# A change to a kernel

A Trainium2 kernel in Tile. Each change is traced through the code before it is run; then its result is given, and at the end why.

## The inputs

From the reference program:

~~~python
D_MODEL = 1024
BATCH = 1
SEQ = 256
DEPTH = 2
HEAD_DIM = 64
HEADS_PER_GROUP = 8
DILATION_GROUPS = ((128, 1), (512, 4), (2048, 16))
N_GROUPS = len(DILATION_GROUPS)
N_ATTN_HEADS = N_GROUPS * HEADS_PER_GROUP
QKV_WIDTH = N_ATTN_HEADS * HEAD_DIM
ATTN_OUT = HEADS_PER_GROUP * HEAD_DIM
CONV_WIDTH = D_MODEL
CONV_K = 3
D_FF = ((8 * D_MODEL // 3) + 127) // 128 * 128
IN_WIDTH = 3 * QKV_WIDTH + 3 * CONV_WIDTH + 2 * D_MODEL
NUM_BUCKETS = 32
MAX_DISTANCE = 2048
BLOCK = 128
N_SUB = 3
EPS = 1e-6
NEG_INF = -1e30
DEPTH_2 = 1
CHUNK = 64
N_HEADS = 16
N_KV_HEADS = 4
WINDOW = 128
WINDOW_CHUNKS = WINDOW // CHUNK
N_BUCKETS = 32
MAX_DISTANCE_2 = 128
LRU_WIDTH = D_MODEL
LRU_BLOCKS = 16
LRU_BLOCK = LRU_WIDTH // LRU_BLOCKS
CONV_WIDTH_2 = 4
LRU_C = 8.0
D_FF_2 = 2816
RMS_EPS = 1e-6
Q_W = N_HEADS * HEAD_DIM
KV_W = N_KV_HEADS * HEAD_DIM
IN_W = Q_W + 2 * KV_W + 2 * LRU_WIDTH
N_BRANCHES = 2
NEG_INF_2 = -1e30
_drawn_inputs = setup_inputs
def setup_inputs(seed=0):
    out = dict(first_inputs(seed))
    for name, value in second_inputs(seed + 1).items():
        if name != "x":
            out[name + "_2"] = value
    return out
def setup_inputs(seed=0):
    import zlib
    import numpy as np
    out = dict(_drawn_inputs(seed))
    spreads = {}
    factors = {'rg_a_b_2': 4.374, 'attn_sinks_2': 8.0, 'ffn2_post_g_2': 3.552}
    for name, (base, spread) in spreads.items():
        noise = np.random.default_rng([zlib.crc32(name.encode()), seed]).standard_normal(out[name].shape)
        drawn = base * np.exp(spread * noise) if base else spread * noise
        out[name] = __import__('jax').numpy.asarray(drawn.astype(out[name].dtype))
    for name, factor in factors.items():
        out[name] = (out[name] * factor).astype(out[name].dtype)
    return out
~~~

## The kernel

This version passes the check below. Parts that the changes do not touch are left out, as marked.

~~~python
from contextlib import ExitStack
import concourse.bass as bass
import concourse.tile as tile
from concourse import mybir
from concourse._compat import with_exitstack
from concourse.masks import make_identity
F32 = mybir.dt.float32
F32R = mybir.dt.float32r
AF = mybir.ActivationFunctionType
ALU = mybir.AluOpType
AX = mybir.AxisListType
D = 1024
S = 256
DFF = 2816
# ... lines 15 to 24 stand in the diff
    ("ada_b", 144), ("norm_g", 48), ("final_g", 8), ("conv_w", 48),
    ("pre0", 8), ("pre1", 8), ("pre2", 8), ("post0", 8), ("post1", 8), ("post2", 8),
    ("conv_w_2", 32), ("conv_b_2", 8), ("rg_a_b", 8), ("rg_x_b", 8), ("lam", 8),
    ("b_gate", 16), ("sinks", 16),
]:
    PCOL[_name] = (_n, _n + _w)
    _n += _w
# ... lines 32 to 42 stand in the diff
        if p < 2:
# ... lines 44 to 86 stand in the diff
    nc = tc.nc
    ctx.enter_context(tc.manual_schedule())
    order = weight_order()
    one = ctx.enter_context(tc.tile_pool(name="one", bufs=1))
    rawp = ctx.enter_context(tc.tile_pool(name="rawp", bufs=NBUF_RAW))
    wp = ctx.enter_context(tc.tile_pool(name="wp", bufs=NBUF_W))
    tp = ctx.enter_context(tc.tile_pool(name="tp", bufs=2))
    dramp = ctx.enter_context(tc.tile_pool(name="dramp", bufs=1, space=bass.MemoryType.DRAM))
    psp = ctx.enter_context(tc.tile_pool(name="psp", bufs=8, space=bass.MemoryType.PSUM))
    uid = [0]
    def name(s):
        uid[0] += 1
        return f"{s}_{uid[0]}"
    def psum(label="x"):
        n = name(f"ps_{label}")
        return psp.tile([128, 512], F32, tag="ps", name=n)
    def temp(tag, cols=S, bufs=2, dt=F32):
        bufs = 6 if tag == "w" else bufs
        return tp.tile([128, cols], dt, tag=tag, name=name(tag), bufs=bufs)
    x = one.tile([128, 8, S], F32, tag="x", name="x")
    prm = one.tile([128, NPAR], F32, tag="prm", name="prm")
    cs = one.tile([128, D], F32, tag="cs", name="cs")
    modr = one.tile([128, 144], F32, tag="modr", name="modr")
    eff = one.tile([128, 144], F32, tag="eff", name="eff")
    ident = one.tile([128, 128], F32, tag="ident", name="ident")
    ones = one.tile([128, 128], F32, tag="ones", name="ones")
    epst = one.tile([128, 1], F32, tag="epst", name="epst")
    a6 = one.tile([128, 8], F32, tag="a6", name="a6")
    pg = one.tile([128, 24], F32, tag="pg", name="pg")
    spc = one.tile([128, 8], F32, tag="spc", name="spc")
    U = [one.tile([128, 3 + S], F32, tag=f"U{i}", name=f"U{i}") for i in range(3)]
    strips = dramp.tile([40, 384], F32, tag="strips", name="strips")
    def P(n, i=None, w=1):
        a, b = PCOL[n]
# ... lines 121 to 127 stand in the diff
    V, A = nc.vector, nc.scalar
    def f32(ap):
        return ap.bitcast(F32)
    def split(hi, lo, src):
        A.activation(hi, src, AF.Copy)
        V.tensor_tensor(lo, src, f32(hi), op=ALU.subtract)
    class Stream:
# ... lines 135 to 139 left out
                t = rawp.tile([128, 2048], F32, tag="raw", name=f"raw{self.dma}")
# ... lines 141 to 143 left out
        def prep(self):
            i = self.done
            src = self.raw[i // 2][:, (i % 2) * 1024:(i % 2 + 1) * 1024]
            key = order[i]
            if key[0] == "a":
# ... lines 149 to 156 stand in the diff
                split(hi, lo, src)
                self.ready[i] = (hi, lo)
            self.done += 1
# ... lines 160 to 187 stand in the diff
        if hooks:
            try:
                next(hooks[0])
            except StopIteration:
                hooks.pop(0)
    def drain_hooks():
        while hooks:
            run_hooks()
    held = {}
    def mm(key, nk, n, src, post=True):
        xh, xl, cols = src
        ps = psum("".join(map(str, key)) + f"n{n}")
        for k in range(nk):
            b = n * nk + k
            kk = key + (b // 8,)
            if b % 8 == 0 or kk not in held:
                held.clear()
                held[kk] = ws.next(kk)
            hi, lo = held[kk]
            w, wl = hi[:, b % 8], lo[:, b % 8]
            nc.tensor.matmul(ps[:, :cols], w, xh[:, k, :cols], start=k == 0, stop=False)
            nc.tensor.matmul(ps[:, :S], w, xl[:, k, :S], start=False, stop=False)
            nc.tensor.matmul(ps[:, :cols], wl, xh[:, k, :cols], start=False, stop=k == nk - 1)
        if post:
            run_hooks()
        return ps
    class Norm:
        pass
    cur = Norm()
    def rstd_of(acc, tag):
        ps = psum()
# ... lines 219 to 223 left out
        V.tensor_tensor(t, r0, r0, op=ALU.mult)
        V.scalar_tensor_tensor(t, t, -0.5, v, op0=ALU.mult, op1=ALU.mult)
        V.scalar_tensor_tensor(r, t, 1.5, r0, op0=ALU.add, op1=ALU.mult)
        return r
    def square_sum(acc, src, n, scale=None):
        if n == 0:
            A.activation(acc, src, AF.Square, **({} if scale is None else {"scale": scale}))
            return
# ... lines 232 to 254 stand in the diff
    def bc(r, n=2):
        return r[:, None, :].to_broadcast([128, n, S])
    def norm_chain():
        c = cur
        h2 = area("D0", 4096, F32R).rearrange("p (j k n) -> p j k n", j=2, n=S)
        c.HH, c.HL = h2[:, 0], h2[:, 1]
        if c.final is None:
            c.rstd = rstd_of(c.acc, "rstd")
        else:
# ... lines 264 to 271 left out
            V.tensor_scalar(v, a2, 1.0 / D, EPS, op0=ALU.mult, op1=ALU.add)
            V.tensor_tensor(t, r0, r0, op=ALU.mult)
            V.scalar_tensor_tensor(t, t, -0.5, v, op0=ALU.mult, op1=ALU.mult)
            V.scalar_tensor_tensor(r2, t, 1.5, r0, op0=ALU.add, op1=ALU.mult)
# ... lines 276 to 322 stand in the diff
            t = blocks(area(tag, n * S, F32R))
            st += [(t, k) for k in range(n)]
        class Act:
            def __init__(self, first):
                self.at = st[first:first + NF]
            def __getitem__(self, idx):
# ... lines 329 to 338 stand in the diff
            y, b = front(put, 2 * f + 1)
            if b is None:
                V.tensor_tensor(a, y, s, op=ALU.mult)
# ... lines 342 to 344 left out
        drain_hooks()
        src = (AH, AL, S)
# ... lines 347 to 355 left out
    def leave_second(gain, nxt):
        st = {}
# ... lines 358 to 390 left out
    def transposes(pairs, dst):
        for c in range(0, len(pairs), 4):
            part = pairs[c:c + 4]
# ... lines 394 to 401 left out
    def spread_sums(rb):
        ps = psum()
        for tb in range(2):
            nc.tensor.transpose(ps[:, tb * 128:(tb + 1) * 128], rb[:, tb].rearrange("p e d -> p (e d)"), ident)
        R = temp("R", S)
        A.activation(R, ps[:, :S], AF.Copy)
        return R
    def finish_heads(po, R, oh, ol):
        o = temp("w")
        pv = po.rearrange("p (tb e t) -> p e tb t", tb=2, e=2)
        for e in range(2):
            h = slice(64 * e, 64 * e + 64)
            V.tensor_tensor(reverse(o[h]), pv[h, e],
                            R[h].rearrange("p (tb t) -> p tb t", tb=2), op=ALU.mult)
# ... lines 416 to 429 stand in the diff
        f2 = area("D2", 3840)
# ... lines 431 to 453 stand in the diff
                ns = 128 * (tb + 1)
                pl = [psum() for _ in range(2 + tb)]
                outs = ([pl[0][:, :256], pl[0][:, 256:], pl[1][:, :256]] if tb == 0 else pl)
                for g in range(3):
                    q = slice(tb * 128, tb * 128 + 128)
                    ph, plo = KP[0][:, g, :, :ns], KP[1][:, g, :, :ns]
# ... lines 460 to 465 left out
                for g in range(3):
                    o = outs[g].rearrange("p (e s) -> p e s", e=2)
                    for e in range(2):
                        V.tensor_tensor_reduce(
# ... lines 470 to 477 stand in the diff
            yield
            transposes([LG1[:, e, g * 256 + b * 128:g * 256 + (b + 1) * 128]
                        for b in range(2) for g in range(3) for e in range(2)], PT1)
            R = spread_sums(rb)
# ... lines 482 to 488 left out
            for i in range(6):
                c = i * 256
# ... lines 491 to 519 stand in the diff
            t = temp("w")
            A.activation(t, pc[:, :S], AF.Copy)
            ph = mm(("in", l), 8, 52 + i, hs)
            V.tensor_tensor(u[:, 3:], ph[:, :S], t, op=ALU.mult)
            y = temp("w")
            w = [P("conv_w", (l * 3 + j) * 8 + i) for j in range(3)]
            V.tensor_scalar(y, u[:, 3:], w[2], None, op0=ALU.mult)
            V.scalar_tensor_tensor(y, u[:, 2:2 + S], w[1], y, op0=ALU.mult, op1=ALU.add)
            V.scalar_tensor_tensor(y, u[:, 1:1 + S], w[0], y, op0=ALU.mult, op1=ALU.add)
# ... lines 529 to 551 stand in the diff
        ps = [psum() for _ in range(2)]
        for half, key in enumerate(keys):
            hi, lo = (w.rearrange("p k n -> p (k n)").rearrange("p (k n) -> p k n", n=256) for w in ws.next(key))
            for b in range(2):
                c = slice(b * 128, b * 128 + 128)
                for k in range(4):
                    kk = half * 4 + k
                    o = ps[b][:, :256]
                    nc.tensor.matmul(o, cur.HH[:, kk, c], hi[:, k], start=kk == 0, stop=False)
                    nc.tensor.matmul(o, cur.HL[:, kk, c], hi[:, k], start=False, stop=False)
                    nc.tensor.matmul(o, cur.HH[:, kk, c], lo[:, k], start=False, stop=kk == 7)
            run_hooks()
# ... lines 564 to 577 stand in the diff
            return (i, 4 + i) if i < 4 else (4 + i, 8 + i)
# ... lines 579 to 596 stand in the diff
                V.tensor_copy(snk[:, e:e + 1], P("sinks", h))
            for tb in range(2):
                ns = 128 * (tb + 1)
                q = slice(tb * 128, tb * 128 + 128)
# ... lines 601 to 609 stand in the diff
                                           ALU.add, ALU.max, mx[:, e:e + 1])
                softmax_rows(lgs[tb], mx[:, :2], snk, tb, rb)
            if i + 2 < 8:
                load_bias(i + 2)
            yield
            yield
            transposes([lgs[0][:, e] for e in range(2)] + [lgs[1][:, e, :128] for e in range(2)], ptz[0])
            transposes([lgs[1][:, e, 128:] for e in range(2)], ptz[1])
            R = spread_sums(rb)
            yield
            po = psum()
            vc = slice(j * 128, j * 128 + 128)
            nc.tensor.matmul(po[:, :256], VV[:, 0, vc], ptz[0][:, :256], start=True, stop=True)
# ... lines 623 to 702 stand in the diff
                V.scalar_tensor_tensor(Rw[:, c], Rw[:, c], 1.0, dt, op0=ALU.add, op1=ALU.mult)
                V.scalar_tensor_tensor(XCt[:, c], Rw[:, c], 1.0, XCt[:, c], op0=ALU.add, op1=ALU.mult)
                yield
            A.activation(XCt, XCt, AF.Sqrt, scale=-1.0)
            A.activation(Gt, Gt, AF.Gelu_apprx_tanh)
            yield
            for m in range(0, 2048, 512):
                c = slice(m, m + 512)
                V.tensor_tensor(Iw[:, c], Iw[:, c], XCt[:, c], op=ALU.mult)
                for i in range(m // S, m // S + 2):
                    b = slice(i * S, i * S + S)
# ... lines 714 to 797 stand in the diff
            mixer1(l, lv)
        else:
            ffn(2 * l + s // 2, lv)
    ffn(4, leave_second(pg[:, 0:8], entries[7]))
# ... lines 802 to 813 left out
def _strips():
    import numpy as np
    onehot = np.zeros((128, 4, 384), np.float32)
    smask = np.zeros((8, 3, 384), np.float32)
# ... lines 818 to 821 left out
        onehot[_bucket_first(np.maximum(rel, 0)), g, i] = 1.0
# ... lines 823 to 825 left out
def pack(inp):
    import numpy as np
    order = weight_order()
# ... lines 829 to 836 left out
    mats = {}
# ... lines 838 to 848 left out
    mats["ao2",] = f["w_attn_out_2"][0][rows]
    for t, key in enumerate(order):
        dst = wts[t // 2, :, t % 2]
        kind = key[0]
# ... lines 853 to 858 stand in the diff
                w, c = f["w_in"][l], (24 + 4 * g + 2 * p) * 128
            else:
                w, c, half = in2, 1280, key[1]
# ... lines 862 to 879 left out
    par = np.zeros((128, NPAR), np.float32)
# ... lines 881 to 894 left out
    tabs = np.zeros((128, 4, 128), np.float32)
# ... lines 896 to 898 left out
    onehot, smask = _strips()
    xT = np.ascontiguousarray(f["x"][0].T.reshape(8, 128, S).transpose(1, 0, 2))
    return [wts.reshape(-1, 128, 2048), xT, np.ascontiguousarray(f["c"]), par, tabs, onehot, smask]
def kernel(**inputs):
# ... lines 903 to 908 left out
    args = [nc.dram_tensor(n, a.shape, F32, kind="ExternalInput").ap() for n, a in zip(names, packed)]
    args.append(nc.dram_tensor("out", (128, 8, S), F32, kind="ExternalOutput").ap())
# ... lines 911 to 915 left out
~~~

## The check

Each version is built for the chip and then run in the instruction-level simulator with its race detector on. The run must end, and the outputs must be finite and agree with the reference within bounds. A version can fail by a data race, a semaphore race, a deadlock, NaN or inf, wrong values, a read of memory that it has not written, or a refusal by the build. The simulator fills memory that was never written with NaN and refuses most reads of bytes that still belong to an earlier tile. Tile gives a tile its slot at its first write; tiles of one tag take their slots in the order in which the code first writes them, while other ready work may be reordered; a deadlock over slots is found when the kernel is built.

## Change 1, to the kernel above

~~~diff
--- before.py
+++ after.py
@@ -15,10 +15,10 @@
 NF = DFF // 128
 EPS = 1e-6
 NEG = -1e30
-NBUF_RAW = 4
+NBUF_RAW = 3
 NBUF_W = 5
 LEAD = NBUF_W - 1
-N_SPECIAL = 6
+N_SPECIAL = 12
 PCOL = {}
 _n = 0
 for _name, _w in [
@@ -32,11 +32,11 @@
 NPAR = _n
 def _ffn_order(i):
     o = []
-    for f in range(NF):
+    for f in range(4 if i == 0 else 0, NF):
         o += [("g", i, f), ("u", i, f)]
     return o + [("d", i, j) for j in range(NF)]
 def _mix1_order(l):
-    o = []
+    o = [("in", l, 60 + i) for i in range(16)]
     for p in range(4):
         o += [("in", l, 12 + 4 * g + p) for g in range(3)]
         o += [("in", l, 4 * g + p) for g in range(3)]
@@ -44,43 +44,45 @@
             o += [("v", l, g, p, half) for g in range(3) for half in range(2)]
     for i in range(8):
         o += [("in", l, 44 + i), ("in", l, 52 + i), ("in", l, 36 + i)]
-    o += [("in", l, 60 + i) for i in range(16)]
+    o += [("ao", l, i) for i in range(4)]
     o += [("co", l, i) for i in range(8)]
-    o += [("ao", l, i) for i in range(4)]
     o += [("wo", l, i) for i in range(8)]
     return o
 def _mix2_order():
-    o = [("in2", 8), ("in2", 9)] + [("in2", i) for i in range(4)]
-    o += [("v2", 0), ("v2", 1)]
-    o += [("in2", i) for i in range(4, 8)]
-    o += [("in2", 12 + i) for i in range(16)]
-    o += [("rg", 0), ("rg", 1)]
-    o += [("gt", i) for i in range(16)]
+    o = [("in2", 12 + i) for i in range(16)]
+    o += [("rg", 0), ("rg", 1), ("in2", 8), ("in2", 9), ("v2", 0), ("v2", 1)]
+    for i in range(8):
+        o += [("in2", i), ("gt", 8 + i)]
+    o += [("gt", i) for i in range(8)]
     o += [("ao2", i) for i in range(8)]
     o += [("lo", i) for i in range(8)]
     o += [("wo2", i) for i in range(8)]
     return o
-def _spread(main, extra, first, last):
-    out, n = [], len(extra)
-    done = 0
+def _start_order():
+    o = []
+    for k in range(8):
+        o += [("a", 0, 8 + k), ("a", 0, k), ("s", k)]
+    return o
+def weight_order():
+    subs = [(l, s) for l in range(2) for s in range(3)]
+    main, ends, extra = [], [], []
+    for i, (l, s) in enumerate(subs):
+        part = _mix1_order(l) if s == 1 else _ffn_order(2 * l + s // 2)
+        ends.append(len(main) + len(part) - (8 if s == 1 else NF))
+        main += part
+        kinds = [(l, s, 2)]
+        if i + 1 < len(subs):
+            kinds += [(*subs[i + 1], 1), (*subs[i + 1], 0)]
+        extra.append([("a", kl, ks * 24 + kind * 8 + j) for kl, ks, kind in kinds for j in range(8)])
+    flat = [(t, end - 6) for part, end in zip(extra, ends) for t in part]
+    at = {}
+    n0, rate = len(extra[0]), (ends[-1] - 30 - ends[0]) / (len(flat) - len(extra[0]))
+    for j, (t, end) in enumerate(flat):
+        pos = 2 + (ends[0] - 8) * j / n0 if j < n0 else ends[0] + (j - n0) * rate
+        at.setdefault(int(min(pos, end)), []).append(t)
+    out = _start_order()
     for i, m in enumerate(main):
-        out.append(m)
-        want = n if i + 1 >= last else max(0, (i + 1 - first) * n // (last - first))
-        while done < min(n, want):
-            out.append(extra[done])
-            done += 1
-    return out + extra[done:]
-def weight_order():
-    def ada(l, sub, kind):
-        return [("a", l, sub * 24 + kind * 8 + i) for i in range(8)]
-    subs = [(l, s) for l in range(2) for s in range(3)]
-    out = ada(0, 0, 1) + ada(0, 0, 0)
-    for i, (l, s) in enumerate(subs):
-        main = _mix1_order(l) if s == 1 else _ffn_order(2 * l + s // 2)
-        extra = ada(l, s, 2)
-        if i + 1 < len(subs):
-            extra += ada(*subs[i + 1], 1) + ada(*subs[i + 1], 0)
-        out += _spread(main, extra, 8, 90 if s == 1 else 42)
+        out += [m] + at.get(i, [])
     return out + _ffn_order(4) + _mix2_order() + _ffn_order(5)
 @with_exitstack
 def tile_two_blocks(ctx: ExitStack, tc: tile.TileContext, wts, xT, cvec, par, tabs, onehot, smask, out):
@@ -121,7 +123,7 @@
         return prm[:, a:b] if i is None else prm[:, a + i:a + i + w]
     def blocks(t, n=S):
         return t.rearrange("p (k n) -> p k n", n=n)
-    AREA = {"D0": 16, "D1": 18, "D2": 16, "D3": 12, "D4": 12, "S0": 8}
+    AREA = {"D0": 16, "D1": 18, "D2": 16, "D3": 12, "D4": 8, "D5": 16, "S0": 8}
     def area(tag, cols, dt=F32):
         assert cols <= AREA[tag] * S
         return one.tile([128, cols], dt, tag=tag, name=name(tag))
@@ -149,8 +151,10 @@
                 col = key[1] * 72 + key[2]
                 V.scalar_tensor_tensor(src, src, 1.0, cs, op0=ALU.mult, op1=ALU.mult,
                                        accum_out=modr[:, col:col + 1])
-                if key[2] % 8 == 7:
-                    self.modulate(key[1], key[2] // 24, key[2] % 24 // 8)
+                if i < START:
+                    self.modulate(0, 0, key[2] // 8, key[2] % 8, 1)
+                elif key[2] % 8 == 7:
+                    self.modulate(key[1], key[2] // 24, key[2] % 24 // 8, 0, 8)
             else:
                 hi = wp.tile([128, 1024], F32R, tag="whi", name=f"whi{i}")
                 lo = wp.tile([128, 1024], F32R, tag="wlo", name=f"wlo{i}")
@@ -160,28 +164,30 @@
             if i % 2 == 1 or self.done == len(order):
                 self.raw.pop(i // 2)
                 self.load()
-        def modulate(self, l, sub, kind):
-            c = l * 72 + sub * 24 + kind * 8
-            e = eff[:, c:c + 8]
-            V.tensor_tensor(e, modr[:, c:c + 8], P("ada_b", c, 8), op=ALU.add)
+        def modulate(self, l, sub, kind, j, w):
+            c = l * 72 + sub * 24 + kind * 8 + j
+            e = eff[:, c:c + w]
+            V.tensor_tensor(e, modr[:, c:c + w], P("ada_b", c, w), op=ALU.add)
             if kind == 1:
-                V.scalar_tensor_tensor(e, e, 1.0, P("norm_g", (l * 3 + sub) * 8, 8), op0=ALU.add, op1=ALU.mult)
+                V.scalar_tensor_tensor(e, e, 1.0, P("norm_g", (l * 3 + sub) * 8 + j, w), op0=ALU.add, op1=ALU.mult)
             if kind == 2 and sub != 1:
                 V.tensor_scalar(e, e, 0.5, None, op0=ALU.mult)
         def next(self, key):
             while order[self.pos][0] == "a":
                 self.pos += 1
             assert order[self.pos] == key, (order[self.pos], key)
-            i, n = self.pos, 0
-            while self.done < len(order) and (self.done <= i or n < LEAD):
+            i = self.pos
+            lead = LEAD if i >= START - 6 else 0
+            while self.done < len(order):
                 j = self.done
                 n = sum(1 for q in range(i + 1, j + 1) if order[q][0] != "a")
-                if j > i and n > LEAD:
+                if j > i and (n > lead or lead == 0):
                     break
                 self.prep()
             self.pos += 1
             hi, lo = self.ready.pop(i)
             return hi.rearrange("p (k n) -> p k n", n=128), lo.rearrange("p (k n) -> p k n", n=128)
+    START = len(_start_order())
     ws = Stream()
     hooks = []
     def run_hooks():
@@ -232,23 +238,30 @@
         sq = temp("w")
         A.activation(sq, src, AF.Square, **({} if scale is None else {"scale": scale}))
         V.tensor_tensor(acc, acc, sq, op=ALU.add)
-    def enter_start(gain, shift, final=None):
+    def enter_start(gain, shift, final=None, by_block=False):
         nonlocal cur
         cur = Norm()
         cur.gain, cur.shift, cur.final = gain, shift, final
+        cur.special = 18 if by_block else N_SPECIAL
         cur.cols = S + 2 if shift is not None else S
         cur.acc = temp("acc", bufs=1)
         if final is not None:
             cur.acc2 = temp("acc2", bufs=1)
         cur.XH = blocks(one.tile([128, 8 * (S + 2)], F32R, tag="XH", name=name("XH")), S + 2)
         cur.XL = blocks(area("S0", 2048, F32R))
-        if shift is not None:
-            V.tensor_copy(cur.XH[:, :, S], shift)
-            V.tensor_tensor(cur.XH[:, :, S + 1], shift, f32(cur.XH[:, :, S]), op=ALU.subtract)
-    def enter_block(n):
+        if shift is not None and not by_block:
+            enter_shift(0, 8)
+    def enter_shift(n, w):
+        sh = cur.shift[:, n:n + w]
+        V.tensor_copy(cur.XH[:, n:n + w, S], sh)
+        V.tensor_tensor(cur.XH[:, n:n + w, S + 1], sh, f32(cur.XH[:, n:n + w, S]), op=ALU.subtract)
+    def enter_block(n, sums=True):
         A.activation(cur.XH[:, n, :S], x[:, n], AF.Copy, scale=cur.gain[:, n:n + 1])
         V.scalar_tensor_tensor(cur.XL[:, n], x[:, n], cur.gain[:, n:n + 1], f32(cur.XH[:, n, :S]),
                                op0=ALU.mult, op1=ALU.subtract)
+        if sums:
+            enter_sums(n)
+    def enter_sums(n):
         square_sum(cur.acc, x[:, n], n)
         if cur.final is not None:
             square_sum(cur.acc2, x[:, n], n, cur.final[:, n:n + 1])
@@ -276,47 +289,86 @@
             c.rstd = temp("rstd", bufs=1)
             V.tensor_tensor(c.rstd, r2, c.rx, op=ALU.mult)
         yield
-        ht = blocks(temp("ht", 4 * S, 1))
-        for n in range(0, 8, 2):
-            t3 = ht[:, n % 4:n % 4 + 2]
-            V.tensor_tensor(t3, x[:, n:n + 2], bc(c.rstd), op=ALU.mult)
+        for n in range(8):
+            z, g = temp("w"), c.gain[:, n:n + 1]
+            V.scalar_tensor_tensor(z, x[:, n], g, c.rstd, op0=ALU.mult, op1=ALU.mult)
             if c.shift is not None:
-                for j in range(2):
-                    V.tensor_scalar(t3[:, j], t3[:, j], c.gain[:, n + j:n + j + 1], c.shift[:, n + j:n + j + 1],
-                                    op0=ALU.mult, op1=ALU.add)
-                split(c.HH[:, n:n + 2], c.HL[:, n:n + 2], t3)
+                sh = c.shift[:, n:n + 1]
+                A.activation(c.HH[:, n], z, AF.Identity, bias=sh)
+                V.scalar_tensor_tensor(c.HL[:, n], z, sh, f32(c.HH[:, n]), op0=ALU.add, op1=ALU.subtract)
             else:
-                for j in range(2):
-                    g = c.gain[:, n + j:n + j + 1]
-                    A.activation(c.HH[:, n + j], t3[:, j], AF.Copy, scale=g)
-                    V.scalar_tensor_tensor(c.HL[:, n + j], t3[:, j], g, f32(c.HH[:, n + j]),
-                                           op0=ALU.mult, op1=ALU.subtract)
+                split(c.HH[:, n], c.HL[:, n], z)
             yield
         if c.final is not None:
-            for n in range(0, 8, 2):
-                V.tensor_tensor(x[:, n:n + 2], x[:, n:n + 2], bc(c.rx), op=ALU.mult)
-                for j in range(2):
-                    V.tensor_scalar(x[:, n + j], x[:, n + j], c.final[:, n + j:n + j + 1], None, op0=ALU.mult)
+            for n in range(8):
+                V.scalar_tensor_tensor(x[:, n], x[:, n], c.final[:, n:n + 1], c.rx, op0=ALU.mult, op1=ALU.mult)
                 yield
     def source(i):
-        if i < N_SPECIAL:
+        if i < cur.special:
             return (cur.XH, cur.XL, cur.cols)
         return (cur.HH, cur.HL, S)
-    def front(ps, i):
-        if i >= N_SPECIAL:
+    def front(ps, i, into=None):
+        if i >= cur.special:
             return ps[:, :S], None
-        y = temp("w")
+        y = temp("w") if into is None else into
         V.tensor_tensor(y, ps[:, :S], cur.rstd, op=ALU.mult)
         if cur.shift is None:
             return y, None
         b = temp("fb", 1, bufs=4)
         V.tensor_reduce(b, ps[:, S:S + 2], axis=AX.X, op=ALU.add)
         return y, b
-    def whole(ps, i):
-        y, b = front(ps, i)
-        if b is not None:
-            A.activation(y, y, AF.Identity, bias=b)
-        return y
+    def constants():
+        c4 = area("D4", 2048)
+        oh = c4[:, :1536].rearrange("p (g n) -> p g n", g=4)
+        tb_ = c4[:, 1536:].rearrange("p (g n) -> p g n", g=4)
+        mk = area("D3", 1152)[:8].rearrange("p (g n) -> p g n", g=3)
+        nc.gpsimd.dma_start(oh, onehot)
+        nc.gpsimd.dma_start(tb_, tabs)
+        nc.gpsimd.dma_start(mk, smask)
+        for g in range(4):
+            ps = psum()
+            nc.tensor.matmul(ps[:, :384], tb_[:, g], oh[:, g], start=True, stop=True)
+            h = 8 if g < 3 else 16
+            st = temp("ht", 2 * S, 1)
+            if g < 3:
+                V.tensor_tensor(st[:h, :384], ps[:h, :384], mk[:, g], op=ALU.add)
+            else:
+                V.tensor_copy(st[:h, :384], ps[:h, :384])
+            nc.gpsimd.dma_start(strips[8 * g:8 * g + h], st[:h, :384])
+        y8, z8, s8, q8 = (temp(f"sp{i}", 8, 1) for i in range(4))
+        V.tensor_scalar(y8, P("lam"), -1.0, None, op0=ALU.mult)
+        V.tensor_tensor(z8, y8, P("lam"), op=ALU.min)
+        A.activation(z8, z8, AF.Exp)
+        V.tensor_scalar(s8, z8, 2.0, None, op0=ALU.add)
+        V.reciprocal(s8, s8)
+        V.tensor_tensor(s8, s8, z8, op=ALU.mult)
+        V.tensor_tensor(q8, s8, s8, op=ALU.mult)
+        V.tensor_scalar(z8, q8, 2.0 / 15, 2.0 / 13, op0=ALU.mult, op1=ALU.add)
+        for k in (11, 9, 7, 5, 3, 1):
+            V.tensor_tensor(z8, z8, q8, op=ALU.mult)
+            V.tensor_scalar(z8, z8, 2.0 / k, None, op0=ALU.add)
+        V.tensor_tensor(z8, z8, s8, op=ALU.mult)
+        V.scalar_tensor_tensor(z8, y8, 0.0, z8, op0=ALU.max, op1=ALU.add)
+        V.tensor_scalar(spc, z8, -4.0, None, op0=ALU.mult)
+        V.tensor_tensor(a6, P("final_g"), P("pre0"), op=ALU.mult)
+        for j, f in enumerate((0.5, 1.0, 0.5)):
+            V.tensor_scalar(pg[:, 8 * j:8 * j + 8], P(f"post{j}"), f, None, op0=ALU.mult)
+    def first_products():
+        for n in range(8):
+            enter_sums(n)
+        chain = norm_chain()
+        next(chain)
+        hooks.append(chain)
+        ps = [psum(f"s{n}") for n in range(8)]
+        for k in range(8):
+            hi, lo = ws.next(("s", k))
+            enter_shift(k, 1)
+            enter_block(k, False)
+            for n in range(8):
+                nc.tensor.matmul(ps[n][:, :S + 2], hi[:, n], cur.XH[:, k], start=k == 0, stop=False)
+                nc.tensor.matmul(ps[n][:, :S], hi[:, n], cur.XL[:, k], start=False, stop=False)
+                nc.tensor.matmul(ps[n][:, :S + 2], lo[:, n], cur.XH[:, k], start=False, stop=k == 7)
+        return ps
     def ffn(i, leave):
         st = []
         for tag, n in (("D1", 18), ("D2", 16), ("D3", 10)):
@@ -329,10 +381,18 @@
                 t, k = self.at[idx[1]]
                 return t[:, k, idx[2]] if len(idx) > 2 else t[:, k]
         AH, AL = Act(0), Act(NF)
-        hooks.append(norm_chain())
+        if i == 0:
+            first = first_products()
+        else:
+            hooks.append(norm_chain())
         for f in range(NF):
-            pgt = mm(("g", i), 8, f, source(2 * f))
-            put = mm(("u", i), 8, f, source(2 * f + 1))
+            if i == 0 and f == 12:
+                constants()
+            if i == 0 and f < 4:
+                pgt, put = first[2 * f:2 * f + 2]
+            else:
+                pgt = mm(("g", i), 8, f, source(2 * f))
+                put = mm(("u", i), 8, f, source(2 * f + 1))
             y, b = front(pgt, 2 * f)
             s, a = temp("w"), temp("w")
             A.activation(s, y, AF.Silu, **({} if b is None else {"bias": b}))
@@ -416,14 +476,22 @@
         split(oh, ol, o)
     def reverse(ap):
         return ap.rearrange("p (b t) -> p b t", b=2)[:, :, ::-1]
-    def toeplitz(dst, head):
-        src = strips[head, 0:1]
-        nc.gpsimd.dma_start(dst, bass.AP(tensor=src.tensor, offset=src.offset, ap=[[1, 128], [1, S]]))
+    def toeplitz(dst, row, groups):
+        src = strips[row, 0:1]
+        step = [[1, 128], [8 * 384, groups], [1, S]] if groups > 1 else [[1, 128], [1, S]]
+        nc.gpsimd.dma_start(dst, bass.AP(tensor=src.tensor, offset=src.offset, ap=step))
     def put_queries(hi, lo, y):
         h3, l3 = (a.rearrange("p (b t) -> p b t", b=2) for a in (hi, lo))
         A.activation(h3, reverse(y), AF.Copy, scale=0.125)
         V.scalar_tensor_tensor(l3, reverse(y), 0.125, f32(h3), op0=ALU.mult, op1=ALU.subtract)
     def mixer1(l, leave):
+        SG = area("D5", 4096).rearrange("p (j k n) -> p j k n", j=2, n=S)
+        hooks.append(norm_chain())
+        for i in range(16):
+            y, b = front(mm(("in", l), 8, 60 + i, source(i)), i)
+            A.activation(SG[:, i // 8, i % 8], y, AF.Sigmoid, **({} if b is None else {"bias": b}))
+        drain_hooks()
+        hs = (cur.HH, cur.HL, S)
         r1 = area("D1", 4608, F32R)
         KP = [r1[:, j * 1536:(j + 1) * 1536].rearrange("p (g e s) -> p g e s", g=3, e=2) for j in range(2)]
         Qv = r1[:, 3072:].rearrange("p (j g s) -> p j g s", j=2, g=3)
@@ -431,23 +499,17 @@
         VV = [f2[:, j * 1536:(j + 1) * 1536].rearrange("p (b g n) -> p b g n", b=2, g=3) for j in range(2)]
         PT0 = f2[:, 3072:]
         f3 = area("D3", 3072)
-        BI = [f3[:, j * 1536:(j + 1) * 1536].rearrange("p (e g s) -> p e g s", e=2, g=3) for j in range(2)]
-        f4 = area("D4", 3072)
-        LG1 = f4[:, :1536].rearrange("p (e n) -> p e n", e=2)
-        PT1 = f4[:, 1536:]
-        keep = {}
+        B = f3[:, :1536].rearrange("p (e g s) -> p e g s", e=2, g=3)
+        LG1 = f3[:, 1536:].rearrange("p (e n) -> p e n", e=2)
+        PT1 = area("D4", 1536)
+        OT = area("S0", 2048, F32R).rearrange("p (j k n) -> p j k n", j=2, k=4)
         for j in range(2):
             nc.gpsimd.memset(f32(KP[j][64:128, :, 0]), 0.0)
             nc.gpsimd.memset(f32(KP[j][0:64, :, 1]), 0.0)
         def load_bias(p):
             for e in range(2):
-                for g in range(3):
-                    toeplitz(BI[p % 2][:, e, g], g * 8 + 2 * p + e)
+                toeplitz(B[:, e], 2 * p + e, 3)
         def attend(p):
-            B = BI[p % 2]
-            if p == 0:
-                keep["OT"] = area("S0", 2048, F32R).rearrange("p (j k n) -> p j k n", j=2, k=4)
-            OT = keep["OT"]
             LG0 = temp("ht", 768, 1).rearrange("p (e n) -> p e n", e=2)
             rb = temp("rb", 256).rearrange("p (b e d) -> p b e d", b=2, e=2)
             for tb in range(2):
@@ -470,8 +532,8 @@
                             lg[:, e, g * ns:(g + 1) * ns], o[:, e], B[:, e, g, S - ns:] if tb == 0 else B[:, e, g],
                             1.0, -3e38 if g == 0 else mx[:, g - 1, e:e + 1], ALU.add, ALU.max, mx[:, g, e:e + 1])
                 softmax_rows(lg, mx[:, 2], None, tb, rb)
-            if p < 2:
-                load_bias(p + 2)
+            if p < 3:
+                load_bias(p + 1)
             yield
             yield
             transposes([LG0[:, e, g * 128:(g + 1) * 128] for g in range(3) for e in range(2)], PT0)
@@ -491,29 +553,21 @@
                 nc.tensor.matmul(po[:, 256:], vt[:, i // 3, i % 3, vc], PT1[:, c:c + 256], start=i == 0, stop=i == 5)
             finish_heads(po, R, OT[:, 0, p], OT[:, 1, p])
         load_bias(0)
-        load_bias(1)
-        hooks.append(norm_chain())
-        cnt = 0
         for p in range(4):
             for g in range(3):
-                y = whole(mm(("in", l), 8, 12 + 4 * g + p, source(cnt)), cnt)
-                cnt += 1
+                y = mm(("in", l), 8, 12 + 4 * g + p, hs)[:, :S]
                 for e in range(2):
                     h = slice(64 * e, 64 * e + 64)
                     A.activation(KP[0][h, g, e], y[h], AF.Copy)
                     V.tensor_tensor(KP[1][h, g, e], y[h], f32(KP[0][h, g, e]), op=ALU.subtract)
             for g in range(3):
-                y = whole(mm(("in", l), 8, 4 * g + p, source(cnt)), cnt)
-                cnt += 1
+                y = mm(("in", l), 8, 4 * g + p, hs)[:, :S]
                 put_queries(Qv[:, 0, g], Qv[:, 1, g], y)
             if p < 2:
-                assert cnt >= N_SPECIAL
                 for g in range(3):
                     direct_v([("v", l, g, p, half) for half in range(2)], [VV[p][:, b, g] for b in range(2)])
-                    cnt += 2
             drain_hooks()
             hooks.append(attend(p))
-        hs = (cur.HH, cur.HL, S)
         for i in range(8):
             u = U[i % 3]
             pc = mm(("in", l), 8, 44 + i, hs)
@@ -529,23 +583,18 @@
             pb = mm(("in", l), 8, 36 + i, hs)
             V.tensor_tensor(y, pb[:, :S], y, op=ALU.mult)
             if i == 0:
-                drain_hooks()
                 Z = area("D1", 4096, F32R).rearrange("p (j k n) -> p j k n", j=2, n=S)
             split(Z[:, 0, i], Z[:, 1, i], y)
-        OT = keep["OT"]
-        SG = area("D2", 4096).rearrange("p (j k n) -> p j k n", j=2, n=S)
-        for i in range(16):
-            ps = mm(("in", l), 8, 60 + i, hs)
-            A.activation(SG[:, i // 8, i % 8], ps[:, :S], AF.Sigmoid)
+        drain_hooks()
+        for i in range(8):
+            ps = mm(("ao", l), 4, i, (OT[:, 0], OT[:, 1], S))
+            V.tensor_tensor(SG[:, 1, i], ps[:, :S], SG[:, 1, i], op=ALU.mult)
+        M = area("D0", 4096, F32R).rearrange("p (j k n) -> p j k n", j=2, n=S)
         for i in range(8):
             ps = mm(("co", l), 8, i, (Z[:, 0], Z[:, 1], S))
             V.tensor_tensor(SG[:, 0, i], ps[:, :S], SG[:, 0, i], op=ALU.mult)
-        M = area("D0", 4096, F32R).rearrange("p (j k n) -> p j k n", j=2, n=S)
-        for i in range(8):
-            ps = mm(("ao", l), 4, i, (OT[:, 0], OT[:, 1], S))
-            V.tensor_tensor(SG[:, 1, i], ps[:, :S], SG[:, 1, i], op=ALU.mult)
-            V.tensor_tensor(SG[:, 1, i], SG[:, 1, i], SG[:, 0, i], op=ALU.add)
-            split(M[:, 0, i], M[:, 1, i], SG[:, 1, i])
+            V.tensor_tensor(SG[:, 0, i], SG[:, 0, i], SG[:, 1, i], op=ALU.add)
+            split(M[:, 0, i], M[:, 1, i], SG[:, 0, i])
         for i in range(8):
             leave(i, mm(("wo", l), 8, i, (M[:, 0], M[:, 1], S)))
     def direct_v(keys, dst):
@@ -564,14 +613,54 @@
         A.activation(dst[0], ps[0][:, :256], AF.Copy)
         V.tensor_copy(dst[1], ps[1][:, :256])
     def mixer2(leave):
-        Q = area("D1", 4096, F32R).rearrange("p (j k n) -> p j k n", j=2, n=S)
-        KP = area("D4", 2048, F32R).rearrange("p (j b e s) -> p j b e s", j=2, b=2, e=2)
+        xg = area("D5", 4096)
+        XCt, Gt = xg[:, :2048], xg[:, 2048:]
+        XC, G = blocks(XCt), blocks(Gt)
+        XCR = area("D1", 4096, F32R).rearrange("p (j k n) -> p j k n", j=2, n=S)
+        hooks.append(norm_chain())
+        for i in range(8):
+            u = U[i % 3]
+            y, _ = front(mm(("in2",), 8, 12 + i, source(i)), i, u[:, 3:])
+            y = XC[:, i]
+            V.tensor_scalar(y, u[:, 0:S], P("conv_w_2", i), P("conv_b_2", i), op0=ALU.mult, op1=ALU.add)
+            for j in range(1, 4):
+                V.scalar_tensor_tensor(y, u[:, j:j + S], P("conv_w_2", j * 8 + i), y, op0=ALU.mult, op1=ALU.add)
+            split(XCR[:, 0, i], XCR[:, 1, i], y)
+        for i in range(8):
+            ps = mm(("in2",), 8, 20 + i, source(8 + i))
+            if 8 + i < cur.special:
+                front(ps, 8 + i, G[:, i])
+            else:
+                A.activation(G[:, i], ps[:, :S], AF.Copy)
+        drain_hooks()
+        hs = (cur.HH, cur.HL, S)
         f2 = area("D2", 4096)
-        VV = f2[:, :512].rearrange("p (b n) -> p b n", b=2)
-        BI = [f2[:, 512 + 512 * j:1024 + 512 * j].rearrange("p (e s) -> p e s", e=2) for j in range(2)]
-        LGZ = [f2[:, 1536 + 768 * j:1536 + 768 * (j + 1)] for j in range(2)]
-        ptz = f2[:, 3072:3584], f2[:, 3584:3840]
-        keep = {}
+        Rw, Iw = f2[:, :2048], f2[:, 2048:]
+        R, I = blocks(Rw), blocks(Iw)
+        for j in range(2):
+            hi, lo = ws.next(("rg", j))
+            for q in range(4):
+                i = j * 4 + q
+                ps = psum("rg")
+                for z in range(2):
+                    o = ps[:, z * S:(z + 1) * S]
+                    nc.tensor.matmul(o, hi[:, 2 * q + z], XCR[:, 0, i], start=True, stop=False)
+                    nc.tensor.matmul(o, hi[:, 2 * q + z], XCR[:, 1, i], start=False, stop=False)
+                    nc.tensor.matmul(o, lo[:, 2 * q + z], XCR[:, 0, i], start=False, stop=True)
+                A.activation(R[:, i], ps[:, :S], AF.Sigmoid, bias=P("rg_a_b", i))
+                A.activation(I[:, i], ps[:, S:], AF.Sigmoid, bias=P("rg_x_b", i))
+                A.activation(R[:, i], R[:, i], AF.Tanh, scale=spc[:, i:i + 1])
+        r1 = area("D1", 3584, F32R)
+        KP = r1[:, :2048].rearrange("p (j b e s) -> p j b e s", j=2, b=2, e=2)
+        QR = [r1[:, 2048 + 512 * j:2560 + 512 * j].rearrange("p (j s) -> p j s", j=2) for j in range(3)]
+        f3 = area("D3", 3072)
+        VV = f3[:, :512].rearrange("p (b n) -> p b n", b=2)
+        BI = [f3[:, 512 + 512 * j:1024 + 512 * j].rearrange("p (e s) -> p e s", e=2) for j in range(2)]
+        LG = f3[:, 1536:2304]
+        lgs = (LG[:, :256].rearrange("p (e s) -> p e s", e=2), LG[:, 256:].rearrange("p (e s) -> p e s", e=2))
+        ptz = f3[:, 2304:2816], f3[:, 2816:3072]
+        OH = blocks(area("S0", 2048, F32R))
+        OL = blocks(one.tile([128, 2048], F32R, tag="XH", name=name("OL")))
         nc.gpsimd.memset(f32(KP[64:128, :, :, 0]), 0.0)
         nc.gpsimd.memset(f32(KP[0:64, :, :, 1]), 0.0)
         def heads(i):
@@ -579,18 +668,13 @@
         def load_bias(i):
             b = BI[i % 2]
             for e, h in enumerate(heads(i)):
-                toeplitz(b[:, e], 24 + h)
+                toeplitz(b[:, e], 24 + h, 1)
             nc.gpsimd.memset(b[64:128, :, 192:256], NEG)
             nc.gpsimd.memset(b[0:64, :, 0:64], NEG)
         def attend(i):
             B = BI[i % 2]
             j = i // 4
-            if i == 0:
-                keep["OH"] = blocks(area("S0", 2048, F32R))
-                keep["OL"] = blocks(one.tile([128, 2048], F32R, tag="XH", name=name("OL")))
-            OH, OL = keep["OH"], keep["OL"]
-            lgz = LGZ[i % 2]
-            lgs = (lgz[:, :256].rearrange("p (e s) -> p e s", e=2), lgz[:, 256:].rearrange("p (e s) -> p e s", e=2))
+            Q = QR[i % 3]
             rb = temp("rb", 256).rearrange("p (b e d) -> p b e d", b=2, e=2)
             snk = temp("snk", 2, 3)
             for e, h in enumerate(heads(i)):
@@ -601,9 +685,9 @@
                 ps = psum()
                 o = ps[:, :2 * ns].rearrange("p (e s) -> p e s", e=2)
                 ph, plo = KP[:, 0, j, :, :ns], KP[:, 1, j, :, :ns]
-                nc.tensor.matmul(o, Q[:, 0, i, q], ph, start=True, stop=False)
-                nc.tensor.matmul(o, Q[:, 1, i, q], ph, start=False, stop=False)
-                nc.tensor.matmul(o, Q[:, 0, i, q], plo, start=False, stop=True)
+                nc.tensor.matmul(o, Q[:, 0, q], ph, start=True, stop=False)
+                nc.tensor.matmul(o, Q[:, 1, q], ph, start=False, stop=False)
+                nc.tensor.matmul(o, Q[:, 0, q], plo, start=False, stop=True)
                 mx = temp("mx", 6, 3)
                 for e in range(2):
                     V.tensor_tensor_reduce(lgs[tb][:, e], o[:, e], B[:, e, S - ns:], 1.0, snk[:, e:e + 1],
@@ -623,80 +707,21 @@
             nc.tensor.matmul(po[:, 256:], VV[:, 0, vc], ptz[0][:, 256:], start=True, stop=False)
             nc.tensor.matmul(po[:, 256:], VV[:, 1, vc], ptz[1], start=False, stop=True)
             finish_heads(po, R, OH[:, i], OL[:, i])
-        def attend_all():
-            live, i = [], 0
-            while live or i < 8:
-                if i < 8 and len(live) < 2:
-                    live.append(attend(i))
-                    i += 1
-                for g in list(live):
-                    try:
-                        next(g)
-                    except StopIteration:
-                        live.remove(g)
-                yield
         for i in range(2):
             load_bias(i)
-        hooks.append(norm_chain())
         for c in range(2):
-            y = whole(mm(("in2",), 8, 8 + c, source(c)), c)
+            y = mm(("in2",), 8, 8 + c, hs)[:, :S]
             for e in range(2):
                 h = slice(64 * e, 64 * e + 64)
                 A.activation(KP[h, 0, c, e], y[h], AF.Copy)
                 V.tensor_tensor(KP[h, 1, c, e], y[h], f32(KP[h, 0, c, e]), op=ALU.subtract)
-        def queries(i, cnt):
-            y = whole(mm(("in2",), 8, i, source(cnt)), cnt)
-            put_queries(Q[:, 0, i], Q[:, 1, i], y)
-        for i in range(4):
-            queries(i, 2 + i)
-        assert N_SPECIAL <= 6
-        drain_hooks()
         direct_v([("v2", 0), ("v2", 1)], [VV[:, b] for b in range(2)])
-        hooks.append(attend_all())
-        hs = (cur.HH, cur.HL, S)
-        XCt = area("D3", 2048)
-        XC = blocks(XCt)
-        for i in range(4, 8):
-            queries(i, 99)
-        for i in range(8):
-            u = U[i % 3]
-            ps = mm(("in2",), 8, 12 + i, hs)
-            A.activation(u[:, 3:], ps[:, :S], AF.Copy)
-            y = XC[:, i]
-            V.tensor_scalar(y, u[:, 0:S], P("conv_w_2", i), P("conv_b_2", i), op0=ALU.mult, op1=ALU.add)
-            for j in range(1, 4):
-                V.scalar_tensor_tensor(y, u[:, j:j + S], P("conv_w_2", j * 8 + i), y, op0=ALU.mult, op1=ALU.add)
-        drain_hooks()
-        Gt = area("D4", 2048)
-        G = blocks(Gt)
-        XCR = area("D1", 4096, F32R).rearrange("p (j k n) -> p j k n", j=2, n=S)
-        for i in range(8):
-            ps = mm(("in2",), 8, 20 + i, hs)
-            A.activation(G[:, i], ps[:, :S], AF.Copy)
-            if i % 2 == 0:
-                split(XCR[:, 0, i:i + 2], XCR[:, 1, i:i + 2], XC[:, i:i + 2])
-        f2 = area("D2", 4096)
-        Rw, Iw = f2[:, :2048], f2[:, 2048:]
-        R, I = blocks(Rw), blocks(Iw)
-        for j in range(2):
-            hi, lo = ws.next(("rg", j))
-            for q in range(4):
-                i = j * 4 + q
-                ps = psum()
-                for z in range(2):
-                    o = ps[:, z * S:(z + 1) * S]
-                    nc.tensor.matmul(o, hi[:, 2 * q + z], XCR[:, 0, i], start=True, stop=False)
-                    nc.tensor.matmul(o, hi[:, 2 * q + z], XCR[:, 1, i], start=False, stop=False)
-                    nc.tensor.matmul(o, lo[:, 2 * q + z], XCR[:, 0, i], start=False, stop=True)
-                A.activation(R[:, i], ps[:, :S], AF.Sigmoid, bias=P("rg_a_b", i))
-                A.activation(I[:, i], ps[:, S:], AF.Sigmoid, bias=P("rg_x_b", i))
-                A.activation(R[:, i], R[:, i], AF.Tanh, scale=spc[:, i:i + 1])
         def recurrence():
             for m in range(0, 2048, 512):
                 c = slice(m, m + 512)
                 V.tensor_tensor(Iw[:, c], Iw[:, c], XCt[:, c], op=ALU.mult)
                 dt = temp("ht", 2 * S, 1)
-                V.tensor_scalar(dt, Rw[:, c], -1.0, 1.0, op0=ALU.mult, op1=ALU.add)
+                A.activation(dt, Rw[:, c], AF.Identity, bias=ones[:, :1], scale=-1.0)
                 V.reciprocal(dt, dt)
                 yield
                 V.scalar_tensor_tensor(XCt[:, c], Rw[:, c], 2.0, dt, op0=ALU.mult, op1=ALU.mult)
@@ -714,84 +739,69 @@
                     V.tensor_tensor_scan(XCt[:, b], Rw[:, b], Iw[:, b], 0.0, op0=ALU.mult, op1=ALU.add)
                 V.tensor_tensor(XCt[:, c], XCt[:, c], Gt[:, c], op=ALU.mult)
                 yield
-        hooks.append(recurrence())
-        SG = area("D1", 4096).rearrange("p (j k n) -> p j k n", j=2, n=S)
-        for i in range(16):
+        hb = temp("hb", 16, 1)
+        V.tensor_scalar(hb, P("b_gate"), 0.5, None, op0=ALU.mult)
+        side = recurrence()
+        T1 = blocks(area("D4", 2048))
+        live = []
+        def both():
+            while True:
+                for g in list(live):
+                    if next(g, 0) == 0:
+                        live.remove(g)
+                next(side, None)
+                yield
+        hooks.append(both())
+        for i in range(8):
+            q = QR[i % 3]
+            put_queries(q[:, 0], q[:, 1], mm(("in2",), 8, i, hs)[:, :S])
+            live.append(attend(i))
+            ps = mm(("gt",), 8, 8 + i, hs)
+            A.activation(T1[:, i], ps[:, :S], AF.Tanh, bias=hb[:, 8 + i:9 + i], scale=0.5)
+        while live:
+            run_hooks()
+        T0 = None
+        for i in range(8):
             ps = mm(("gt",), 8, i, hs)
-            A.activation(SG[:, i // 8, i % 8], ps[:, :S], AF.Sigmoid, bias=P("b_gate", i))
-        drain_hooks()
-        Y = area("D0", 4096, F32R).rearrange("p (j k n) -> p j k n", j=2, n=S)
-        OH, OL = keep["OH"], keep["OL"]
+            if i == 0:
+                for _ in side:
+                    pass
+                hooks.clear()
+                T0 = blocks(area("D2", 2048))
+            A.activation(T0[:, i], ps[:, :S], AF.Tanh, bias=hb[:, i:i + 1], scale=0.5)
+        Y = area("D1", 4096, F32R).rearrange("p (j k n) -> p j k n", j=2, n=S)
         for i in range(8):
             ps = mm(("ao2",), 8, i, (OH, OL, S))
-            V.tensor_tensor(SG[:, 1, i], ps[:, :S], SG[:, 1, i], op=ALU.mult)
+            V.scalar_tensor_tensor(T1[:, i], T1[:, i], 1.0, ps[:, :S], op0=ALU.add, op1=ALU.mult)
             if i % 2 == 0:
                 split(Y[:, 0, i:i + 2], Y[:, 1, i:i + 2], XC[:, i:i + 2])
-        M = area("D2", 4096, F32R).rearrange("p (j k n) -> p j k n", j=2, n=S)
+        M = area("D0", 4096, F32R).rearrange("p (j k n) -> p j k n", j=2, n=S)
         for i in range(8):
             ps = mm(("lo",), 8, i, (Y[:, 0], Y[:, 1], S))
-            V.tensor_tensor(SG[:, 0, i], ps[:, :S], SG[:, 0, i], op=ALU.mult)
-            V.tensor_tensor(SG[:, 0, i], SG[:, 0, i], SG[:, 1, i], op=ALU.add)
-            split(M[:, 0, i], M[:, 1, i], SG[:, 0, i])
+            V.scalar_tensor_tensor(T0[:, i], T0[:, i], 1.0, ps[:, :S], op0=ALU.add, op1=ALU.mult)
+            V.tensor_tensor(T0[:, i], T0[:, i], T1[:, i], op=ALU.add)
+            A.activation(M[:, 0, i], T0[:, i], AF.Copy, scale=0.5)
+            V.scalar_tensor_tensor(M[:, 1, i], T0[:, i], 0.5, f32(M[:, 0, i]), op0=ALU.mult, op1=ALU.subtract)
         for i in range(8):
             leave(i, mm(("wo2",), 8, i, (M[:, 0], M[:, 1], S)))
-    nc.scalar.dma_start(prm, par)
-    nc.scalar.dma_start(cs, cvec.to_broadcast([128, D]))
+    nc.sync.dma_start(cs, cvec.to_broadcast([128, D]))
+    nc.sync.dma_start(prm, par)
     for _ in range(NBUF_RAW):
         ws.load()
     nc.scalar.dma_start(x, xT)
     nc.gpsimd.memset(ones, 1.0)
     nc.gpsimd.memset(epst, EPS)
+    A.activation(cs, cs, AF.Silu)
     make_identity(nc, ident)
     for u in U:
         nc.gpsimd.memset(u[:, :3], 0.0)
-    A.activation(cs, cs, AF.Silu)
-    c4 = area("D4", 2048)
-    oh = c4[:, :1536].rearrange("p (g n) -> p g n", g=4)
-    tb_ = c4[:, 1536:].rearrange("p (g n) -> p g n", g=4)
-    mk = area("D3", 1152)[:8].rearrange("p (g n) -> p g n", g=3)
-    nc.gpsimd.dma_start(oh, onehot)
-    nc.gpsimd.dma_start(tb_, tabs)
-    nc.gpsimd.dma_start(mk, smask)
-    for g in range(4):
-        ps = psum()
-        nc.tensor.matmul(ps[:, :384], tb_[:, g], oh[:, g], start=True, stop=True)
-        h = 8 if g < 3 else 16
-        st = temp("ht", 2 * S, 1)
-        if g < 3:
-            V.tensor_tensor(st[:h, :384], ps[:h, :384], mk[:, g], op=ALU.add)
-        else:
-            V.tensor_copy(st[:h, :384], ps[:h, :384])
-        nc.gpsimd.dma_start(strips[8 * g:8 * g + h], st[:h, :384])
-    y8, z8, s8, q8 = (temp(f"sp{i}", 8, 1) for i in range(4))
-    V.tensor_scalar(y8, P("lam"), -1.0, None, op0=ALU.mult)
-    V.tensor_tensor(z8, y8, P("lam"), op=ALU.min)
-    A.activation(z8, z8, AF.Exp)
-    V.tensor_scalar(s8, z8, 2.0, None, op0=ALU.add)
-    V.reciprocal(s8, s8)
-    V.tensor_tensor(s8, s8, z8, op=ALU.mult)
-    V.tensor_tensor(q8, s8, s8, op=ALU.mult)
-    V.tensor_scalar(z8, q8, 2.0 / 15, 2.0 / 13, op0=ALU.mult, op1=ALU.add)
-    for k in (11, 9, 7, 5, 3, 1):
-        V.tensor_tensor(z8, z8, q8, op=ALU.mult)
-        V.tensor_scalar(z8, z8, 2.0 / k, None, op0=ALU.add)
-    V.tensor_tensor(z8, z8, s8, op=ALU.mult)
-    V.scalar_tensor_tensor(z8, y8, 0.0, z8, op0=ALU.max, op1=ALU.add)
-    V.tensor_scalar(spc, z8, -4.0, None, op0=ALU.mult)
-    V.tensor_tensor(a6, P("final_g"), P("pre0"), op=ALU.mult)
-    for j, f in enumerate((0.5, 1.0, 0.5)):
-        V.tensor_scalar(pg[:, 8 * j:8 * j + 8], P(f"post{j}"), f, None, op0=ALU.mult)
     def col(l, s, kind):
         c = l * 72 + s * 24 + kind * 8
         return eff[:, c:c + 8]
-    for _ in range(16):
-        ws.prep()
     subs = [(l, s) for l in range(2) for s in range(3)]
     entries = [(col(l, s, 1), col(l, s, 0)) for l, s in subs]
     entries += [(a6, None, P("final_g")), (P("pre1"), None), (P("pre2"), None), None]
-    enter_start(*entries[0])
-    for n in range(8):
-        enter_block(n)
+    enter_start(*entries[0], by_block=True)
     for i, (l, s) in enumerate(subs):
         lv = leave_first(col(l, s, 2), entries[i + 1])
         if s == 1:
@@ -853,6 +863,10 @@
         if kind == "a":
             _, l, j = key
             dst[:] = f["ada_w"][l][:, j * 128:(j + 1) * 128].T
+        elif kind == "s":
+            k = slice(key[1] * 128, key[1] * 128 + 128)
+            for q in range(8):
+                dst[:, q * 128:(q + 1) * 128] = mats["gu"[q % 2], 0][k, q // 2 * 128:q // 2 * 128 + 128]
         elif kind in ("v", "v2"):
             if kind == "v":
                 _, l, g, p, half = key
~~~

### Trace

1. The hunks in the diff's order.
   - Constants: `NBUF_RAW` 4→3, `N_SPECIAL` 6→12.
   - Weight order: new `("s", k)` tiles replace g/u 0..3 of ffn 0. The `"a"` tiles are respread, and both mixers are reordered.
   - `AREA`: D4 12→8, new D5 of 16.
   - `Stream`: per-column modulate at the start, new lead rule.
   - `enter_*` and `norm_chain`: per block, using `w` temps.
   - `front` gains `into`. `constants` moves into ffn 0 at f=12. `first_products` holds 8 PSUM tiles.
   - `mixer1`: gates first in D5, single bias buffer, Z without a drain before it.
   - `mixer2`: recurrence beside attention, ring `QR`, one LG/ptz, tanh gates.
   - Start-up and `pack`: `"s"` packing.

2. Start order. Does every gain exist when used? Items are a(8+k), a(k), s(k). `modulate(0, 0, key[2] // 8, key[2] % 8, 1)` gives kind 1 column k, then kind 0 column k. `ws.next(("s", 0))` has i=2 and lead 0. It preps 0, 1, 2 and breaks at j=3. `enter_shift(k, 1)` and `enter_block(k, False)` follow it, so column k of `eff` is written. The last, k=7, has i=23 with both columns prepped. Closed.

3. Weight slots. At k=6, i=20≥18, so lead is 4: tile 20 and four more are ready, five against `NBUF_W = 5`. These are wide tiles 7 to 11, and the eleventh takes the slot of the sixth (item 17), whose matmuls were emitted at k=5. Raw: a pair is popped after its odd item and then one load follows, so three slots only shorten prefetch. Closed.

4. Spread order. ends[0] is 36 of 58 and n0=24, so positions run from 2 to 28.8, below 30. Later tiles are clipped by `min(pos, end)` with end six before the last phase. Positions never decrease, so `key[2] % 8 == 7` still comes last in its group. Every earlier `"a"` is prepped before the first `d` or `wo` tile. The count stays equal: 8 `s` tiles replace 8 g/u tiles. Closed.

5. PSUM in `first_products`. `next(chain)` runs `rstd_of` before the eight `psum` calls. Eight tiles fill 8 slots, each one bank of 258 columns. Nothing else takes PSUM until f=4, because f<4 skips `mm`. By then `front` has read tiles 0..7. Each bank sees `start` once, at k=0, so no other group clears its bits; the Trainium skill's PSUM page ties `first_mm` to its whole bank. Packing puts q even to g and q odd to u with block q//2, matching `first[2*f:2*f+2]`. The layout of `mats["g", 0]` is left out. Closed as far as printed.

6. Does HH exist at the first ordinary source? In ffn 0, products 8..17 give 10 hook runs and 8 blocks remain. In the other subs, 12 runs come before product 12 against 1+8. The final case writes x only after all HH blocks. Mixer 2's products 12..15 are G blocks 4..7, also after 12 runs. Closed.

7. `constants()` inside ffn 0 takes `area("D3", 1152)` while the ffn's own D3 tile already exists. Is that a clash or a deadlock? `st` is 18+16+10 blocks and `AL` starts at 22, so AL[0..11] are D2 blocks 4..15 and AL[12] is D3 block 0. Its first write is at f=12, after `constants()`. A slot is taken at first write, so mk is written and read first, then released. D4 is free there. `spc`, `a6`, `pg` and `strips` are all used later. Closed.

8. `toeplitz` with three groups: row 2p+e with step 3072 reaches row 7+16=23 of 40, and in-row offset 127+255=382<384. `B[:, e]` is [128, 3, 256]. `load_bias(p + 1)` follows both tb passes of attend(p), and the DMA waits on those reads by Tile's tracking. Closed.

9. Mixer 1, D1: Z no longer waits for a drain. Does attend(3) still need KP or Qv? Its first segment runs in the mm of 44, before Z's first split, and reads them all. Printed later segments use LG, PT, VV and OT, which lie in ht, D3, D4, D2 and S0. Lines 482–488 are left out. VV stays in D2 until the drain. OT's first write comes after XL's last read at product 11. M takes D0 after `hs` is last read. The `ao` keys precede `co` in both places. Closed.

10. PSUM operands read straight: `V.tensor_tensor(KP[1]..., y[h], f32(KP[0]...))` has one PSUM input, the legal number. ACT on partitions 64–127 beside DVE on 0–63 touches different quadrants, and Tile orders same-bank pairs. Closed.

11. Mixer 2, first half. `shift` is None, so `front(..., u[:, 3:])` returns no bias. D1 goes XCR→r1 after the `rg` matmuls. r1 is 2048+3·512=3584 columns. f3 ends at 2816+256=3072. OH and OL take S0 and XH after product 11. The order of keys in `_mix2_order` matches the calls.

12. Does the single LG/ptz collide between heads? The first hook run for attend(0) is in gt 8: logits. The run in in2 1 does nothing, the run in gt 9 does the transposes, and in2 2 does the values. In the gt 9 run attend(0) stands before attend(1) in `list(live)`, so LG is read before attend(1) writes it. ptz(0) is read in in2 2, before attend(1)'s transposes in gt 10. A middle head, 4, follows the same two-run shift. Head 7 finishes in `while live: run_hooks()`. `next(g, 0) == 0` is false for a yielded None, and the endless `both` is never drained but cleared. `QR[i % 3]` is read in the run right after its write. Closed.

13. Recurrence. `for _ in side` finishes it before T0 takes D2. `ht` is used only by `dt` there. 1−R through Identity with scale −1 and bias `ones[:, :1]` is the same expression. Y takes D1 after all heads. Gates: sigmoid is 0.5(1+tanh(z/2)); bias is halved in `hb`, scale 0.5, and the final 0.5 is in M. M in D0 follows the last `hs` read. Values agree.

14. Space, in bytes. Changes: D5 +16384, D4 −4096, raw −8192, ht −1024, hb +64: +3136. Printed total:
   - areas 96256, weights 40960, raw 24576
   - x 8192, XH 8256, cs 4096, U 3108, w 6144, prm 1568
   - acc, acc2 and rstd 3072, ht 3072, rb and R 4096
   - small ones about 2400

   The sum is about 205800 against about 208 KiB. Some 7 KB remain for the temps in omitted lines (`rx` and the like), so a fit is likely but not fully provable.

15. Weighing. No fault is found. The riskiest new access is mk in D3 during ffn 0, closed by `if i == 0 and f == 12` standing before AL[12]'s first write. Next is the shared LG, closed by the order of `for g in list(live)`. The remaining doubt is space taken by omitted temps and the omitted `mats` layout. The forecast is a pass.

Verdict before the run: it passes the check (chance of passing: 82 in 100).

### Result

The version passed the check.

## Why change 1 passed

A near version deadlocked:

~~~text
DeadlockException: Deadlock detected!
Tile raw18_618 (needed by I-619, InstDMACopy from kernel.py::143) is waiting for a slot of tag 'raw' of pool 'rawp' (bufs=3); all of that tag's slots are held by raw15_428, raw16_435, raw17_470.
Tile ps_x_30_505 (needed by I-506, InstMatmult from kernel.py::330) is waiting for a slot of tag 'ps' of pool 'psp' (bufs=8); all of that tag's slots are held by ps_s0_20_148, ps_s1_21_149, ps_s2_22_150, ps_s3_23_151, ps_s4_24_152, ps_s5_25_153, ps_s6_26_154, ps_s7_27_155.
If the tiles on a line above must be live at the same time, raise bufs= for their tag or give some of them another tag.
  line 924, in kernel: with tile.TileContext(nc) as tc:
~~~

From that version to this one:

~~~diff
--- before.py
+++ after.py
@@ -384,8 +384,9 @@
         if i == 0:
             first = first_products()
-            constants()
         else:
             hooks.append(norm_chain())
         for f in range(NF):
+            if i == 0 and f == 12:
+                constants()
             if i == 0 and f < 4:
                 pgt, put = first[2 * f:2 * f + 2]
~~~

The tightest place is PSUM after `first_products`. It keeps eight `psum(f"s{n}")` tiles open, and tag `ps` has exactly 8 slots. Their printed readers are the `front` calls of `f` 0 to 3, two tiles each. Under `manual_schedule()`, a `psum()` emitted before the first of those reads asks for a ninth slot, and if its own VectorE reads stand ahead of them, none of the eight can be freed for it.

The near version called `constants()` there. Its loop does `ps = psum()` and a matmul, which is likely the blocked `ps_x_30_505`. The message lists `ps_s0_20_148` to `ps_s7_27_155` as holding all eight slots. The reads that would free them stand later in the code. The stalled DMA of `raw18_618` is likely a consequence: the preps that would release the raw tiles stand behind the same block.

Here `if i == 0 and f == 12:` moves the call. The eight tiles are read by the end of `f` 3, and `mm` tiles rotate from `f` 4 on, each with a later reader that does not need `constants()`. The call still precedes the first write of the ffn's D3 tile, at `AL[12]`, and the later use of `strips`, `spc`, `a6` and `pg`.

On a chip. No chip run of this version is shown, and a pass in the simulator leaves that open.

The trace in hindsight. The forecast was right. Step 5 decided it: "Nothing else takes PSUM until f=4", with all eight tiles read by then. It did not name `constants()` as the caller that could break this.

Step 15 ranks mk in D3 as "the riskiest new access". The near version's message shows the PSUM slots are the real edge. The D3 order holds for a call at `f` 0 as well.

Step 14 is false in "about 2400": the printed small tiles sum to 2644 bytes unpadded, so the total is 206040 and about 6,800 bytes remain. The build settles the space doubt.

Steps 5 and 9 touched left-out lines; the pass settles the `mats` layout within the check's bounds. Step 13's "`ht` is used only by `dt`" rested on printed lines alone.

To carry over. When a change holds as many PSUM tiles open as the tag has slots, check every `psum()` call emitted between their first writes and their last reads, including calls hidden in a moved setup helper.
